# A change to a kernel

A Trainium2 kernel in Tile. Each change is traced through the code before it is run; then its result is given, and at the end why.

## The inputs

From the reference program:

~~~python
D_MODEL = 1024
BATCH = 1
SEQ = 2048
DEPTH = 2
GRID_W = 64
NA_HEADS = 8
NA_HEAD_DIM = 64
NA_WIN_ROWS = 8
NA_WIN_COLS = 16
NA_QBLOCK = 16
NA_KBLOCK = NA_QBLOCK + NA_WIN_COLS
WIDTH_A = NA_HEADS * NA_HEAD_DIM
GLA_HEADS = 4
GLA_DK = 64
GLA_DV = 128
GLA_RANK = 16
GLA_GATE_NORM = 16.0
WIDTH_B = GLA_HEADS * GLA_DV
HGRN_HEADS = 4
HGRN_DIM = 128
WIDTH_C = HGRN_HEADS * HGRN_DIM
SSD_HEADS = 8
SSD_HEAD_DIM = 64
SSD_GROUPS = 2
SSD_STATE = 128
SSD_CONV = 4
SSD_CHUNK = 64
WIDTH_D = SSD_HEADS * SSD_HEAD_DIM
SSD_CONV_CH = WIDTH_D + 2 * SSD_GROUPS * SSD_STATE
CONV_PAD = (SSD_CONV // 2, (SSD_CONV - 1) // 2)
REC_CHUNK = 16
N_EVEN = (DEPTH + 1) // 2
N_ODD = DEPTH // 2
EVEN_SPLITS = (WIDTH_A, WIDTH_A, WIDTH_A, WIDTH_A, GLA_HEADS * GLA_DK, GLA_HEADS * GLA_DK, WIDTH_B, WIDTH_B, GLA_RANK, GLA_RANK)
ODD_SPLITS = (WIDTH_C, WIDTH_C, WIDTH_C, WIDTH_C, WIDTH_C, WIDTH_D, SSD_CONV_CH, SSD_HEADS, SSD_HEADS)
DEEPNORM_ALPHA = (2 * DEPTH) ** 0.25
~~~

The reference program's inputs, by name, type and shape:

~~~text
x: float32 [1, 2048, 1024]
c: float32 [1, 1024]
ada_w: float32 [2, 1024, 3072]
ada_b: float32 [2, 3072]
ln_g: float32 [2, 1024]
ln_b: float32 [2, 1024]
e_w_in: float32 [1, 1024, 3616]
e_rpb: float32 [1, 8, 15, 31]
e_gla_w_up: float32 [1, 2, 16, 256]
e_gla_b: float32 [1, 2, 256]
e_gla_norm_g: float32 [1, 128]
e_w_out: float32 [1, 1024, 1024]
o_w_in: float32 [1, 1024, 4112]
hgrn_lb: float32 [2, 512]
o_hgrn_norm_g: float32 [1, 128]
o_conv_w: float32 [1, 4, 1024]
o_conv_b: float32 [1, 1024]
o_dt_bias: float32 [1, 2, 8]
o_a_log: float32 [1, 2, 8]
o_d_skip: float32 [1, 8]
o_ssm_norm_g: float32 [1, 512]
o_w_out: float32 [1, 1024, 1024]
~~~

## The kernel

This version passes the check below. Parts that the changes do not touch are left out, as marked.

~~~python
import math
from contextlib import ExitStack
import numpy as np
import concourse.bass as bass
import concourse.tile as tile
from concourse import mybir
from concourse._compat import with_exitstack
F32 = mybir.dt.float32
F32R = mybir.dt.float32r
I32 = mybir.dt.int32
AF = mybir.ActivationFunctionType
ALU = mybir.AluOpType
AX = mybir.AxisListType
PSUM = bass.MemoryType.PSUM
DRAM = bass.MemoryType.DRAM
P = 128
S = 2048
D = 1024
# ... lines 19 to 30 left out
def ada_sum(e, pool, wtag, wbufs, atag, csil, ada_w, part):
    nc = e.nc
    acc = pool.tile([P, D], F32, name="acc", tag=atag, bufs=wbufs)
    for d in range(ND):
# ... lines 35 to 38 left out
        else:
            nc.vector.scalar_tensor_tensor(acc, w, csil[:, d:d + 1], acc, ALU.mult, ALU.add)
    return acc
def ada_cols(e, pool, wtag, wbufs, atag, bank, csil, ada_w, b_col, name):
# ... lines 43 to 46 left out
    for part in range(2):
        acc = ada_sum(e, pool, wtag, wbufs, atag, csil, ada_w, part)
        pc = bank("adc")
        for j in range(ND):
            nc.tensor.matmul(pc[:, j:j + 1], acc[:, j * P:(j + 1) * P], e.ones[:, 0:1], start=True, stop=True)
        nc.vector.scalar_tensor_tensor(cols[:, part * ND:(part + 1) * ND], pc[:, :ND], float(part),
                                       bcol[:, part * ND:(part + 1) * ND], ALU.add, ALU.add)
    return cols
def ada_gate(e, pool, wtag, wbufs, atag, bank, csil, ada_w, b_row, name):
    nc = e.nc
    gate = pool.tile([P, D], F32, name="modg")
    nc.sync.dma_start(gate, b_row.broadcast_to([P, D]))
    acc = ada_sum(e, pool, wtag, wbufs, atag, csil, ada_w, 2)
    for j in range(2):
        pg = bank("adg")
        sl = slice(j * 512, (j + 1) * 512)
        nc.tensor.matmul(pg, e.ones, acc[:, sl], start=True, stop=True)
        nc.vector.tensor_tensor(gate[:, sl], pg, gate[:, sl], ALU.add)
    return gate
HALF = S // 2
WMAX = 272
class InProj:
    def __init__(self, e, st, x_dram, cols, w_flat, name):
        tc = e.tc
        self.e, self.x, self.cols, self.w = e, x_dram, cols, w_flat
        self.wp = st.enter_context(tc.tile_pool(name=f"wp{name}", bufs=1, reuse_waits="tile"))
        self.hp = st.enter_context(tc.tile_pool(name=f"hp{name}", bufs=1, reuse_waits="tile"))
        self.sp = st.enter_context(tc.tile_pool(name=f"sp{name}", bufs=1, reuse_waits="tile"))
        self.ps = st.enter_context(tc.tile_pool(name=f"pp{name}", bufs=1, reuse_waits="tile", space=PSUM))
        self.loaded = {}
    def build(self, half):
# ... lines 78 to 80 left out
        for g in range(2):
            r0 = half * HALF + g * 512
            for d0 in range(0, ND, 2):
                xt = self.wp.tile([P, 4, 2 * P], F32, name="xt", tag="wraw", bufs=e.raw_bufs)
                nc.sync.dma_start(xt, self.x[r0:r0 + 512, d0 * P:(d0 + 2) * P].rearrange("(t p) c -> p t c", p=P))
                for d in (d0, d0 + 1):
                    pt = self.ps.tile([P, 512], F32, name="pt", tag="o", bufs=e.o_bufs)
                    for i in range(4):
                        nc.tensor.transpose(pt[:, i * P:(i + 1) * P], xt[:, i, (d - d0) * P:(d - d0 + 1) * P], e.ident)
                    hf = self.sp.tile([P, 512], F32, name="hf", tag="st", bufs=e.st_bufs)
                    nc.vector.tensor_scalar(hf, pt, cols[:, 8 + d:9 + d], cols[:, d:d + 1], ALU.mult, ALU.add)
                    nc.scalar.copy(self.hH[g][:, d, :], hf)
                    nc.gpsimd.tensor_sub(self.hL[g][:, d, :], hf, self.hH[g][:, d, :].bitcast(F32))
    def load(self, u):
# ... lines 95 to 99 left out
        for j in range(2):
# ... lines 101 to 103 left out
            nc.scalar.copy(h[:, sl], raw)
            (nc.vector if e.wl_dve else nc.gpsimd).tensor_sub(l[:, sl], raw, h[:, sl].bitcast(F32))
        return [t.rearrange("p (d n) -> p d n", d=ND) for t in (h, l)]
    def block(self, u, wh, wl, half, g, i):
        e, nc, n = self.e, self.e.nc, u["n"]
        hH, hL = self.hH[g], self.hL[g]
        o = self.ps.tile([P, 512], F32, name="o", tag="o", bufs=e.o_bufs)
        sl = slice(i * P, (i + 1) * P)
        for d in range(ND):
# ... lines 113 to 118 left out
            for m, (a, b) in enumerate(ops):
# ... lines 120 to 135 left out
def ch_evac(e, dsts, funcs, scales, tiles=False):
    nc = e.nc
    def evac(ip, b, t0, o):
# ... lines 139 to 143 left out
        if funcs[b] == AF.Copy and (t0 // 512) % 2:
# ... lines 145 to 148 left out
        else:
            nc.scalar.activation(so, o, funcs[b], scale=scales[b])
        nc.sync.dma_start(dsts[b][:, t0:t0 + 512], st)
    return evac
def tok_evac(e, dst, n, func=AF.Copy, extra=None):
    nc = e.nc
    def evac(ip, t0, o):
        st = ip.sp.tile([P, 512], F32, name="st", tag="st", bufs=e.st_bufs)
        if func == AF.Copy and (t0 // P) % 2:
# ... lines 158 to 166 left out
        nc.sync.dma_start(dst[t0:t0 + P, :], st[:, :256])
        if extra is not None:
            extra(ip, t0, st[:, 256:n])
    return evac
CH = 128
SC = 4
SW = SC * CH
NSEG = S // SW
def view(t, off, dims, p0=0, p1=P):
    a = t[p0:p1]
    return bass.AP(tensor=a.tensor, offset=a.offset + off, ap=[list(a.ap[0])] + [list(d) for d in dims])
class Rec:
    def __init__(self, e, pool, ps, heads, gcol, diag_scale, cd, name):
        self.e, self.pool, self.ps, self.heads, self.gcol = e, pool, ps, heads, gcol
        self.diag_scale, self.name, self.cd, self.od = diag_scale, name, cd, 1 - cd
        dr = e.dram
        self.opart = [[dr.tile([P, SW], F32, name=f"op{name}_{h}_{s}") for s in range(NSEG)] for h in range(len(heads))]
        self.qo = [dr.tile([P, SW], F32, name=f"qb{name}_{s}") for s in range(NSEG)]
        self.uo = [dr.tile([P, SW], F32, name=f"ub{name}_{s}") for s in range(NSEG)]
        self.deco = e.const.tile([P, NSEG * SC], F32, name=f"decb{name}")
        self.ca = None
# ... lines 188 to 246 stand in the diff
                    for c in range(SC):
                        for b in range(2):
                            col = c * CH + b * 64
                            oc = c * CH + (1 - b) * 64
                            nc.tensor.matmul(pt[b * 64:(b + 1) * 64, c, :],
                                             Kp[p0:p0 + k, b * SW + col:b * SW + col + 64],
# ... lines 253 to 259 stand in the diff
            kv = view(Kp, 0, [[2 * s, n2], [1, s]])
            nc.vector.tensor_tensor(kv, kv, view(tcur, toff + nb + 1, [[2, n2], [0, s]]), ALU.mult)
            kv = view(Kp, SW + s, [[2 * s, n2], [1, s]])
            nc.gpsimd.tensor_tensor(kv, kv, view(tcur, toff, [[2, n2], [0, s]]), ALU.mult)
            nc.gpsimd.tensor_tensor(view(T, tnext, [[n2, 2], [1, n2]]),
                                    view(tcur, toff, [[nb, 2], [2, n2]]),
                                    view(tcur, toff + 1, [[nb, 2], [2, n2]]), ALU.mult)
            tcur, toff, nb = T, tnext, n2
            tnext += 2 * n2
        cd, od = self.cd, self.od
        nc.gpsimd.tensor_copy(self.deco[:, sg * SC:(sg + 1) * SC], T[:, toff + (1 - od) * SC:toff + (2 - od) * SC])
        nc.sync.dma_start(self.qo[sg], Q[:, (1 - od) * SW:(2 - od) * SW])
        KT = pool.tile([P, 2, SC, CH], F32, name="KT", tag="KT", bufs=e.kt_bufs)
        for d in range(2):
            pk = self.bank("pk").rearrange("p (c k) -> p c k", c=SC)
            for c in range(SC):
                nc.tensor.transpose(pk[:, c, :], Kp[:, d * SW + c * CH:d * SW + (c + 1) * CH], e.ident)
            if d == 0:
                nc.scalar.copy(KT[:, d], pk)
            else:
                nc.vector.tensor_copy(KT[:, d], pk)
        pus = []
        for d in range(2):
            pu = self.bank("pu").rearrange("p (c v) -> p c v", c=SC)
            for c in range(SC):
                for hi, (p0, k, *_r) in enumerate(heads):
                    nc.tensor.matmul(pu[p0:p0 + k, c, :], KT[:, d, c, p0:p0 + k], v[:, c, hi * CH:(hi + 1) * CH],
                                     start=True, stop=True, tile_position=(0, p0))
            pus.append(pu)
        uo = pool.tile([P, SW], F32, name="uo", tag="uo", bufs=e.oo_bufs)
        nc.scalar.copy(uo, pus[od].rearrange("p c v -> p (c v)"))
        nc.sync.dma_start(self.uo[sg], uo)
        if self.ca is None:
            self.ca = pool.tile([P, CH], F32, name="ca", tag=f"ca{self.name}", bufs=2)
            nc.gpsimd.memset(self.ca, 0.0)
        before = self.scan(pool, "stw", e.stw_bufs, "ca", cd, lambda c: T[:, toff + (1 - cd) * SC + c:][:, :1],
                           lambda c: pus[cd][:, c, :])
# ... lines 297 to 303 stand in the diff
            oo = pool.tile([P, SW], F32, name="oo", tag="uo", bufs=e.oo_bufs)
            nc.scalar.copy(oo, po.rearrange("p c v -> p (c v)"))
            nc.sync.dma_start(self.opart[hi][sg], oo)
    def scan(self, pool, tag, bufs, ctag, d, dec, u):
        nc = self.e.nc
        stw = pool.tile([P, SC - 1, CH], F32, name="stw", tag=tag, bufs=bufs)
        nxt = pool.tile([P, CH], F32, name=ctag, tag=f"ca{self.name}", bufs=2)
        order = list(range(SC)) if d == 0 else list(range(SC - 1, -1, -1))
        st = [getattr(self, ctag)] + [stw[:, x, :] for x in range(SC - 1)] + [nxt]
        before = {}
        for x, c in enumerate(order):
            before[c] = st[x]
# ... lines 316 to 339 stand in the diff
            for c in range(SC):
# ... lines 341 to 358 stand in the diff
        cs = slice(sg * SW, (sg + 1) * SW)
        q = pool.tile([P, SW], F32, name="q", tag="q", bufs=2)
        nc.sync.dma_start(q, q_d[:, cs])
        F = pool.tile([P, 2 * SW], F32, name="F", tag="F", bufs=2)
        Q = pool.tile([P, 2 * SW], F32, name="Q", tag="Q", bufs=e.q_bufs)
        Kp = pool.tile([P, 2 * SW], F32, name="Kp", tag="Kp", bufs=2)
        kd = pool.tile([P, SW], F32, name="kd", tag="kd", bufs=1)
        for d, z in enumerate((zf_d, zb_d)):
            nc.sync.dma_start(Kp[:, d * SW:(d + 1) * SW], z[:, cs])
            nc.sync.dma_start(F[:, (1 - d) * SW:(2 - d) * SW], z[:, cs])
        nc.scalar.activation(Kp, Kp, AF.Sigmoid, scale=-1.0)
        nc.scalar.activation(F, F, AF.Sigmoid)
        nc.vector.tensor_scalar(F, F, ub, lb, ALU.mult, ALU.add)
        nc.vector.tensor_scalar(Kp, Kp, ub, None, ALU.mult)
        nc.gpsimd.tensor_tensor(kd, Kp[:, :SW], Kp[:, SW:], ALU.add)
        nc.vector.tensor_tensor(Q.rearrange("p (a b) -> p a b", a=2), F.rearrange("p (a b) -> p a b", a=2),
                                q.unsqueeze(1).broadcast_to([P, 2, SW]), ALU.mult)
        return q, F, Q, Kp, kd
    return prep
def gla_prep(e, pool, bank, q_d, k_d, lr_d, wup, bcol):
    nc = e.nc
    def prep(sg):
        cs = slice(sg * SW, (sg + 1) * SW)
        q = pool.tile([P, SW], F32, name="q", tag="q", bufs=2)
        nc.sync.dma_start(q, q_d[:, cs])
        F = pool.tile([P, 2 * SW], F32, name="F", tag="F", bufs=2)
        Q = pool.tile([P, 2 * SW], F32, name="Q", tag="Q", bufs=e.q_bufs)
        Kp = pool.tile([P, 2 * SW], F32, name="Kp", tag="Kp", bufs=2)
        kd = pool.tile([P, SW], F32, name="kd", tag="kd", bufs=2)
        nc.sync.dma_start(kd, k_d[:, cs])
        m = Q
        for d in range(2):
            lr = pool.tile([16, SW], F32, name="lr", tag="lr", bufs=1)
            nc.sync.dma_start(lr, lr_d[d, :, cs])
            nc.gpsimd.tensor_copy(Kp[:, d * SW:(d + 1) * SW], kd)
            o = (1 - d) * SW
            pz = bank("pz")
            nc.tensor.matmul(pz, wup[:, d, :], lr, start=True, stop=True)
            nc.vector.tensor_scalar(m[:, o:o + SW], pz, bcol[:, d:d + 1], 0.0, ALU.add, ALU.min)
            nc.scalar.activation(F[:, o:o + SW], pz, AF.Abs, bias=bcol[:, d:d + 1])
        nc.scalar.activation(F, F, AF.Exp, scale=-1.0)
        nc.scalar.activation(F, F, AF.Ln, bias=1.0)
        nc.gpsimd.tensor_tensor(m, m, F, ALU.subtract)
        nc.scalar.activation(F, m, AF.Exp, scale=1.0 / 16.0)
        nc.vector.tensor_tensor(Q.rearrange("p (a b) -> p a b", a=2), F.rearrange("p (a b) -> p a b", a=2),
                                q.unsqueeze(1).broadcast_to([P, 2, SW]), ALU.mult)
        return q, F, Q, Kp, kd
    return prep
def v_loader(e, pool, v_d, n):
    nc = e.nc
    def v_load(sg):
        v = pool.tile([P, SC, n], F32, name="v", tag="v", bufs=e.v_bufs)
        nc.sync.dma_start(v, v_d[sg * SW:(sg + 1) * SW, :].rearrange("(c p) n -> p c n", p=P))
# ... lines 412 to 426 left out
def na_index():
    idx = np.full((P, NA_TAB), -1, np.int64)
    for rg in (0, 1, 3):
        for n in (0, 1, 3):
            off = NA_TOFF[NA_RT[rg], NA_CT[n]]
            for qi in range(P):
                r, c = 8 * rg + qi // 16, 16 * n + qi % 16
                rs = min(max(r - 4, 0), 24)
                cs = min(max(c - 8, 0), 48)
                for kr in range(rs, rs + 8):
                    for kc in range(cs, cs + 16):
                        p = (kr - NA_R0[rg]) * NA_W[n] + kc - NA_C0[n]
                        idx[qi, off + p] = (kr - r + 7) * 31 + (kc - c + 15)
    return idx
def na_block(e, pool, ps, bank, rg, hp, q_d, k_d, v_d, vcol, gate_d, tab_d, y_d):
    nc = e.nc
    nr = NA_NR[rg]
    nb = nr // 4
    ts_ = slice(rg * 512, (rg + 1) * 512)
    k0 = NA_R0[rg] * 64
    rt = NA_RT[rg]
# ... lines 448 to 451 left out
    gate = pool.tile([P, 512], F32, name="nag", tag="nag", bufs=2)
    nc.sync.dma_start(gate, gate_d[:, ts_])
    o0, o1 = NA_TOFF[rt, 0], NA_TOFF[rt, 2] + nr * 24
    tabs = []
    for h in range(2):
        t = pool.tile([P, 1280], F32, name="nat", tag="nat", bufs=2)
        nc.sync.dma_start(t[:, :o1 - o0], tab_d[2 * hp + h, :, o0:o1])
        tabs.append(t)
    vs = pool.tile([P, 4, 4, P], F32, name="nav", tag="nav", bufs=2)
    for n in range(4):
        w = NA_W[n]
        for b in range(nb):
            r = NA_R0[rg] // 4 + b
# ... lines 465 to 470 left out
    nc.scalar.copy(qH, q)
    nc.vector.tensor_sub(qL, q, qH.bitcast(F32))
    nc.scalar.copy(kH[:, :nr * 64], k[:, :nr * 64])
    nc.vector.tensor_sub(kL[:, :nr * 64], k[:, :nr * 64], kH[:, :nr * 64].bitcast(F32))
    kHv, kLv = (t.rearrange("p (r c) -> p r c", c=64) for t in (kH, kL))
    yp = ps.tile([P, 4, P], F32, name="nay", tag="nay", bufs=e.nay_bufs)
    for h in range(2):
        p0 = 64 * h
        sl = slice(p0, p0 + 64)
# ... lines 480 to 482 left out
        for n in range(4):
# ... lines 484 to 486 left out
            sc = bank("nas")
            qs = slice(n * P, (n + 1) * P)
            ks = (slice(0, nr), slice(NA_C0[n], NA_C0[n] + w))
            for m, (a, b) in enumerate(((qH, kHv), (qH, kLv), (qL, kHv))):
                nc.tensor.matmul(sc[:, :nk], a[sl, qs], b[sl, ks[0], ks[1]], start=m == 0, stop=m == 2,
                                 tile_position=(p0, 0))
            p = pool.tile([P, 512], F32, name="nap", tag="nap", bufs=e.nap_bufs)
            nc.vector.tensor_tensor_reduce(p[:, :nk], sc[:, :nk], tabs[h][:, off:off + nk], -1.0, 3.0e38,
                                           ALU.add, ALU.min, mx[:, n:n + 1])
            nc.scalar.activation(p[:, :nk], p[:, :nk], AF.Exp, bias=mx[:, n:n + 1], scale=-1.0,
                                 accum_out=sm[:, n:n + 1])
            pr.append(p)
        nc.vector.reciprocal(sm, sm)
        for n in range(4):
# ... lines 501 to 503 left out
            nc.gpsimd.tensor_tensor(p[:, :nk], p[:, :nk], sm[:, n:n + 1].broadcast_to([P, nk]), ALU.mult)
            pt = ps.tile([P, 4, P], F32, name="napt", tag="napt", bufs=e.napt_bufs)
            for b in range(nb):
                nc.tensor.transpose(pt[:4 * w, b, :], p[:, b * 4 * w:(b + 1) * 4 * w], e.ident)
            pts = pool.tile([P, 4, P], F32, name="napts", tag="napts", bufs=3)
            if n % 2:
                nc.vector.tensor_copy(pts[:4 * w, :nb], pt[:4 * w, :nb])
            else:
                nc.scalar.copy(pts[:4 * w, :nb], pt[:4 * w, :nb])
            for b in range(nb):
                nc.tensor.matmul(yp[sl, n, :], vs[:4 * w, n, b, p0:p0 + 64], pts[:4 * w, b, :],
                                 start=b == 0, stop=b == nb - 1, tile_position=(0, p0))
    yo = pool.tile([P, 512], F32, name="nayo", tag="nayo", bufs=2)
    gv = gate.rearrange("p (r n c) -> p n r c", n=4, c=16)
# ... lines 518 to 520 left out
class OutProj:
    def __init__(self, e, pool, bank, w_dram, gate, lng_d, lnb_d, y_d, x_d, out_d):
        nc = e.nc
        self.e, self.pool, self.bank = e, pool, bank
# ... lines 525 to 527 left out
        for c in range(ND):
            raw = pool.tile([P, D], F32, name="woraw", tag="yr", bufs=2)
            nc.sync.dma_start(raw, w_dram[c * P:(c + 1) * P, :])
            nc.vector.tensor_tensor(raw, raw, gate, ALU.mult)
            nc.scalar.copy(self.wH[:, c], raw)
            nc.gpsimd.tensor_sub(self.wL[:, c], raw, self.wH[:, c].bitcast(F32))
        self.lng = pool.tile([P, D], F32, name="lng")
        nc.sync.dma_start(self.lng, lng_d.broadcast_to([P, D]))
        self.lnb = pool.tile([P, D], F32, name="lnb")
        nc.sync.dma_start(self.lnb, lnb_d.broadcast_to([P, D]))
    def tile(self, t):
        e, nc, pool = self.e, self.e.nc, self.pool
        sl = slice(t * P, (t + 1) * P)
        yr = pool.tile([P, ND, P], F32, name="yr", tag="yr", bufs=2)
        nc.sync.dma_start(yr, self.y[:, sl].rearrange("(c p) t -> p c t", p=P))
        xr = pool.tile([P, D], F32, name="xr", tag="xr", bufs=2)
        nc.sync.dma_start(xr, self.x[sl, :])
        yH = pool.tile([P, ND, P], F32R, name="yH", tag="yH", bufs=e.yh_bufs)
        yL = pool.tile([P, ND, P], F32R, name="yL", tag="yL", bufs=e.yh_bufs)
        nc.scalar.copy(yH, yr)
        nc.vector.tensor_sub(yL, yr, yH.bitcast(F32))
        r = pool.tile([P, D], F32, name="r", tag="r", bufs=2)
        st = pool.tile([P, 2, 6], F32, name="bst", tag="bst", bufs=2)
        for n in range(2):
            ns = slice(n * 512, (n + 1) * 512)
            o = self.bank("oo")
            for c in range(ND):
                for m, (a, b) in enumerate(((yH, self.wH), (yH, self.wL), (yL, self.wH))):
                    nc.tensor.matmul(o, a[:, c, :], b[:, c, ns], start=c == 0 and m == 0, stop=c == ND - 1 and m == 2)
            nc.vector.scalar_tensor_tensor(r[:, ns], xr[:, ns], ALPHA, o, ALU.mult, ALU.add)
            nc.vector.bn_stats(st[:, n], r[:, ns])
        mv = pool.tile([P, 2], F32, name="mv", tag="mv", bufs=2)
        nc.vector.bn_aggr(mv, st)
        rs = pool.tile([P, 2], F32, name="rs", tag="rs", bufs=2)
        nc.gpsimd.tensor_scalar(rs[:, 0:1], mv[:, 1:2], 1e-5, None, ALU.add)
        nc.gpsimd.tensor_tensor(rs[:, 0:1], rs[:, 0:1], e.mhalf[:, 0:1], ALU.pow)
        nc.vector.scalar_tensor_tensor(rs[:, 1:2], mv[:, 0:1], -1.0, rs[:, 0:1], ALU.mult, ALU.mult)
        nc.scalar.activation(r, r, AF.Identity, bias=rs[:, 1:2], scale=rs[:, 0:1])
        nc.vector.tensor_tensor(r, r, self.lng, ALU.mult)
        nc.gpsimd.tensor_tensor(r, r, self.lnb, ALU.add)
        nc.sync.dma_start(self.out[sl, :], r)
NC = S // P
class Ssd:
    def __init__(self, e, gcol, dz, y_d):
        self.e, self.dz, self.y, self.gcol = e, dz, y_d, gcol
# ... lines 573 to 577 left out
    def steps(self, pool, tp, bank, dt_raw, dtb_d, alog_d, dskip_d):
        e, nc = self.e, self.e.nc
        W = NC * 16
        row = pool.tile([P, 16], F32, name="dtrow")
        nc.sync.dma_start(row, dtb_d.broadcast_to([P, 16]))
        nea = pool.tile([P, 16], F32, name="nea")
        nc.sync.dma_start(nea, alog_d.broadcast_to([P, 16]))
# ... lines 585 to 594 left out
        nc.scalar.activation(ab, ab, AF.Exp, scale=-1.0)
# ... lines 596 to 616 left out
        for nm, m, d in (("kf", "gt", 0), ("qf", "le", 0), ("kb", "lt", 1), ("qb", "ge", 1)):
            pt = bank("sp")
# ... lines 619 to 624 left out
        pt = bank("sp")
# ... lines 626 to 628 left out
    def conv(self, pool, bank, sg, xbc, cw, cb):
        e, nc = self.e, self.e.nc
        t0 = sg * SW
        lo, hi = max(t0 - 2, 0), min(t0 + SW + 1, S)
        for i in range(8):
# ... lines 634 to 641 left out
            for k in (1, 2, 3):
                nc.vector.scalar_tensor_tensor(acc, xr[:, k:k + SW], cw[:, i, k:k + 1], acc, ALU.mult, ALU.add)
            nc.scalar.activation(xr[:, 0:SW], acc, AF.Sigmoid)
            nc.vector.tensor_tensor(acc, acc, xr[:, 0:SW], ALU.mult)
            if i >= 4:
                nc.sync.dma_start(self.xc[i - 4][:, t0:t0 + SW], acc)
            if i < 6:
                pt = bank("cvt")
                for c in range(SC):
                    nc.tensor.transpose(pt[:, c * P:(c + 1) * P], acc[:, c * P:(c + 1) * P], e.ident)
                tt = pool.tile([P, SW], F32, name="cvtt", tag="cvt", bufs=1)
                nc.scalar.copy(tt, pt)
                nc.sync.dma_start(self.tok[t0:t0 + SW, i * P:(i + 1) * P].rearrange("(c p) n -> p c n", p=P),
                                  tt.rearrange("p (c n) -> p c n", c=SC))
    def backward(self, c, pool, bank):
        nc = self.e.nc
        if c == NC - 1:
            self.sb = pool.tile([P, 512], F32, name="sb", tag="sb", bufs=2)
            nc.gpsimd.memset(self.sb, 0.0)
        nc.sync.dma_start(self.sbd[c], self.sb)
        if c:
            tk = pool.tile([P, 768], F32, name="tk", tag="tk", bufs=1)
            nc.sync.dma_start(tk, self.tok[c * P:(c + 1) * P, :])
            pu = self.update(c, 1, tk, tk[:, 512:], pool, bank)
            new = pool.tile([P, 512], F32, name="sb", tag="sb", bufs=2)
            self.step(new, self.sb, c, 1, pu)
            self.sb = new
    def update(self, c, d, x, b, pool, bank):
# ... lines 670 to 672 left out
        nc.gpsimd.tensor_tensor(xw, x[:, :512].rearrange("p (h q) -> p h q", h=8),
                                ed[:, c, :].unsqueeze(2).broadcast_to([P, 8, 64]), ALU.mult)
        pu = bank("pu")
# ... lines 676 to 679 left out
    def step(self, new, old, c, d, pu):
        nc = self.e.nc
        h8 = lambda t: t.rearrange("p (h q) -> p h q", h=8)
        dec = self.tot[:, c, d * 8:(d + 1) * 8].unsqueeze(2).broadcast_to([P, 8, 64])
        nc.gpsimd.tensor_tensor(h8(new), h8(old), dec, ALU.mult)
        nc.vector.tensor_tensor(new, new, pu, ALU.add)
    def local(self, c, pool, bank):
# ... lines 687 to 697 left out
        k.sb = pool.tile([P, 512], F32, name="sbl", tag="sbl", bufs=2)
        nc.sync.dma_start(k.sb, self.sbd[c])
        pcb = bank("pcb")
# ... lines 701 to 703 left out
        for g in range(2):
            pd = bank("pd")
            for d, (m1, m2) in enumerate((("gt", "le"), ("lt", "ge"))):
# ... lines 707 to 709 left out
                nc.gpsimd.tensor_tensor(rH, e.tri[m2].unsqueeze(1).broadcast_to([P, 4, P]),
                                        self.aH[:, c, h0:h0 + 4].unsqueeze(2).broadcast_to([P, 4, P]), ALU.mult)
                for h in range(4):
                    nc.scalar.activation(rL[:, h], e.tri[m2], AF.Copy, scale=self.aL[:, c, h0 + h:h0 + h + 1])
# ... lines 714 to 718 left out
            for h in range(4):
                hh = g * 4 + h
                nc.scalar.activation(w[:, h], e.tri["le"], AF.Copy, scale=self.dt[:, c, hh:hh + 1])
                nc.vector.scalar_tensor_tensor(w[:, h], e.tri["ge"], self.dt[:, c, 8 + hh:9 + hh], w[:, h],
                                               ALU.mult, ALU.add)
            nc.vector.tensor_tensor(E, E, pcb[:, g * P:(g + 1) * P].unsqueeze(1).broadcast_to([P, 4, P]), ALU.mult)
            nc.vector.tensor_tensor(w, w, E, ALU.mult)
            k.w.append(w)
    def forward(self, c, pool, bank):
# ... lines 728 to 731 left out
        tk, bc, dz, sb = k.tk, k.bc, k.dz, k.sb
# ... lines 733 to 735 left out
        py = bank("py")
        for hh in range(8):
            nc.tensor.matmul(py[:, hh * 64:(hh + 1) * 64], k.w[hh // 4][:, hh % 4], tk[:, hh * 64:(hh + 1) * 64],
                             start=True, stop=True)
        acc = pool.tile([P, 512], F32, name="yacc", tag="yacc", bufs=2)
        nc.gpsimd.tensor_tensor(h8(acc), h8(tk[:, :512]), self.dskip.unsqueeze(2).broadcast_to([P, 8, 64]), ALU.mult)
        nc.vector.tensor_tensor(acc, py, acc, ALU.add)
        for d, st in ((0, self.sf), (1, sb)):
            po = bank("pin")
            for g in range(2):
                nc.tensor.matmul(po[:, g * 256:(g + 1) * 256], bc[:, 2 + g], st[:, g * 256:(g + 1) * 256],
                                 start=True, stop=True)
            t = pool.tile([P, 512], F32, name="ti", tag="ti", bufs=2)
            eq = self.ed["qf" if d == 0 else "qb"][:, c, :].unsqueeze(2).broadcast_to([P, 8, 64])
            nc.vector.tensor_tensor(h8(t), h8(po), eq, ALU.mult)
            nc.gpsimd.tensor_tensor(acc, acc, t, ALU.add)
        if c < NC - 1:
            pu = self.update(c, 0, tk, tk[:, 512:], pool, bank)
# ... lines 754 to 757 left out
        ss = pool.tile([P, 1], F32, name="sss", tag="sss", bufs=2)
        sq = pool.tile([P, 512], F32, name="ssq", tag="ssq", bufs=1)
        nc.scalar.activation(sq, acc, AF.Square, accum_out=ss)
        nc.gpsimd.tensor_scalar(ss, ss, 1.0 / 512, 1e-6, ALU.mult, ALU.add)
        nc.gpsimd.tensor_tensor(ss, ss, e.mhalf[:, 0:1], ALU.pow)
        nc.scalar.activation(acc, acc, AF.Copy, scale=ss)
        pt = bank("pt")
        for i in range(4):
            nc.tensor.transpose(pt[:, i * P:(i + 1) * P], acc[:, i * P:(i + 1) * P], e.ident)
        yo = pool.tile([P, 4, P], F32, name="syo", tag="syo", bufs=2)
        nc.vector.tensor_tensor(yo, pt.rearrange("p (a b) -> p a b", a=4),
                                self.gcol.unsqueeze(2).broadcast_to([P, 4, P]), ALU.mult)
# ... lines 770 to 796 left out
def unit_layout(w, us):
    parts = []
    for _, _, cols in us:
        parts.append(np.ascontiguousarray(w[:, cols].reshape(ND, P, len(cols)).transpose(1, 0, 2)).reshape(-1))
    return np.concatenate(parts)
TRI = ("gt", "lt", "le", "ge")
@with_exitstack
def trunk(ctx, tc, i, out):
# ... lines 805 to 808 left out
    cp = e.const = ctx.enter_context(tc.tile_pool(name="const", bufs=1, reuse_waits="tile"))
    dr = e.dram = ctx.enter_context(tc.tile_pool(name="dram", bufs=1, space=DRAM))
# ... lines 811 to 814 left out
    e.ident = const("ident", [P, P])
    e.ones = cp.tile([P, P], F32, name="ones")
    nc.vector.memset(e.ones, 1.0)
    e.mhalf = cp.tile([P, 16], F32, name="mhalf")
    nc.gpsimd.memset(e.mhalf, -0.5)
# ... lines 820 to 822 left out
    C = AF.Copy
    def banks(pool, tag, bufs):
        return lambda name: pool.tile([P, 512], F32, name=name, tag=tag, bufs=bufs)
    with tc.tile_pool(name="ada0", bufs=1, reuse_waits="tile") as tp, tc.tile_pool(name="ada0s", bufs=1, space=PSUM, reuse_waits="tile") as tps:
        cols = ada_cols(e, tp, "adw", 8, "acc", banks(tps, "b", 2), csil, i["ada_w"][0], i["ada_bc"][0], "0")
# ... lines 828 to 836 left out
    with ExitStack() as st:
        lp = st.enter_context(tc.tile_pool(name="glac", bufs=1, reuse_waits="tile"))
        e.lmask = lp.tile([P, 5, 32], I32, name="lmask")
        gw = lp.tile([16, 2, 256], F32, name="gw")
        gb = lp.tile([P, 2, 2], F32, name="gb")
        for t, n in ((e.lmask, "lmask"), (gw, "gla_w"), (gb, "gla_b")):
            nc.sync.dma_start(t, i[n])
        ip = InProj(e, st, i["x"], cols, i["e_w"], "e")
        mp = st.enter_context(tc.tile_pool(name="gla", bufs=1, reuse_waits="tile"))
        mps = st.enter_context(tc.tile_pool(name="glaps", bufs=1, space=PSUM, reuse_waits="tile"))
        e.o_bufs, e.rg_bufs, e.rf_bufs, e.q_bufs, e.kt_bufs, e.oo_bufs, e.v_bufs, e.stw_bufs, e.raw_bufs, e.st_bufs = 2, 2, 2, 2, 1, 1, 1, 1, 2, 4
        def lr_extra(d):
            cur = {}
            def extra(ip, t0, col):
                if t0 % 512 == 0:
                    cur[0] = ip.ps.tile([P, 512], F32, name="lrp", tag="o", bufs=e.o_bufs)
                r = (t0 % 512) // P
                nc.tensor.transpose(cur[0][:16, r * P:(r + 1) * P], col, e.ident)
                if r == 3:
                    s = ip.sp.tile([P, 512], F32, name="lrs", tag="st", bufs=e.st_bufs)
                    nc.vector.tensor_copy(s[:16], cur[0][:16])
                    nc.sync.dma_start(lr[d, :, t0 - 384:t0 + 128], s[:16])
            return extra
        for t in range(2):
            U[f"bqk{t}"]["evac"] = ch_evac(e, [bq[t], bk[t]], [C, C], [0.125, 1.0])
            U[f"bv{t}"]["evac"] = tok_evac(e, bv[t], 272, extra=lr_extra(t))
            U[f"av{t}"]["evac"] = tok_evac(e, av[t], 256)
            U[f"bg{t}"]["evac"] = ch_evac(e, bg[2 * t:2 * t + 2], [AF.Silu] * 2, [1.0] * 2)
            U[f"ag{t}"]["evac"] = ch_evac(e, ag[2 * t:2 * t + 2], [AF.Silu] * 2, [1.0] * 2)
            U[f"aq{t}"]["evac"] = ch_evac(e, aq[2 * t:2 * t + 2], [C] * 2, [0.125] * 2, True)
            U[f"ak{t}"]["evac"] = ch_evac(e, ak[2 * t:2 * t + 2], [C] * 2, [1.0] * 2)
        recs = [Rec(e, mp, mps, [(64 * j, 64, bg[2 * t + j], y[512 + (2 * t + j) * P:512 + (2 * t + j + 1) * P])
                                 for j in range(2)], gg, 2.0, 0, f"g{t}") for t in range(2)]
# ... lines 870 to 878 stand in the diff
        for half in range(2):
            ip.head([U["bqk0"], U["bqk1"]], half)
            for nm in ("bv0", "bv1"):
                ip.unit(U[nm], half)
            for sg in (2 * half, 2 * half + 1):
                for t in range(2):
                    recs[t].pass_a(sg, preps[t], vls[t], t)
            if half == 0:
                units("bg0 bg1 ag0 ag1 aq0 ak0 aq1 ak1 av0 av1", 0)
# ... lines 888 to 895 stand in the diff
        mp = st.enter_context(tc.tile_pool(name="na", bufs=1, reuse_waits="tile"))
        mps = st.enter_context(tc.tile_pool(name="naps", bufs=1, space=PSUM, reuse_waits="tile"))
        sbank, obank = banks(mps, "nas", 3), banks(mps, "oo", 2)
        e.nap_bufs, e.napt_bufs, e.nay_bufs, e.yh_bufs = 6, 2, 1, 1
        gate = ada_gate(e, wp, "yr", 2, "r", obank, csil, i["ada_w"][0], i["ada_br"][0], "0")
        op = None
        for rg in (3, 2, 1, 0):
            for hp in range(4):
                na_block(e, mp, mps, sbank, rg, hp, aq[hp], ak[hp], av[hp // 2], (hp % 2) * P, ag[hp], i["na_tab"],
                         y[hp * P:(hp + 1) * P])
            if op is None:
                op = OutProj(e, wp, obank, i["e_w_out"], gate, i["ln_g"][0], i["ln_b"][0], y, i["x"], x1)
            for t in range(4 * rg + 3, 4 * rg - 1, -1):
                op.tile(t)
            if rg == 2:
                cols = ada_cols(e, wp, "yr", 2, "r", obank, csil, i["ada_w"][1], i["ada_bc"][1], "1")
    e.silu_by_sigmoid = True
    U = unit_table(o_units())
    cq, cf, cb_, cg = ([chd(f"c{x}{h}") for h in range(4)] for x in ("q", "f", "b", "g"))
    xbc = [chd(f"xbc{j}") for j in range(8)]
    ci, dz = ([dr.tile([S, 256], F32, name=f"{x}{h}") for h in range(2)] for x in ("ci", "dz"))
# ... lines 917 to 921 left out
    for m in ("gt", "lt"):
        e.trir[m] = cp.tile([P, P], F32R, name=f"r_{m}")
        nc.scalar.copy(e.trir[m], e.tri[m])
    y = dr.tile([D, S], F32, name="yy")
    sp = ctx.enter_context(tc.tile_pool(name="ssdc", bufs=1, reuse_waits="tile"))
    with ExitStack() as st:
        lp = st.enter_context(tc.tile_pool(name="hgrnc", bufs=1, reuse_waits="tile"))
# ... lines 929 to 934 left out
        nc.vector.tensor_tensor(hl, hl, mx.unsqueeze(1).broadcast_to([P, 2, 4]), ALU.subtract)
        nc.scalar.activation(hl, hl, AF.Exp)
        nc.vector.tensor_tensor(mx, hl[:, 0], hl[:, 1], ALU.add)
        nc.vector.reciprocal(mx, mx)
        nc.vector.tensor_tensor(hl, hl, mx.unsqueeze(1).broadcast_to([P, 2, 4]), ALU.mult)
        nc.vector.tensor_tensor(lb, hl[:, 0], hl[:, 1], ALU.add)
        nc.vector.tensor_tensor(lb, lb, hl[:, 0], ALU.subtract)
        nc.vector.tensor_scalar(ub, lb, -1.0, 1.0, ALU.mult, ALU.add)
        cw = lp.tile([P, 8, 4], F32, name="cw")
        cbias = lp.tile([P, 8], F32, name="cbias")
        e.lmask = lp.tile([P, 5, 32], I32, name="lmask")
        for t, n in ((e.lmask, "lmask"), (cw, "conv_w"), (cbias, "conv_b")):
            nc.sync.dma_start(t, i[n])
        ip = InProj(e, st, x1, cols, i["o_w"], "o")
        mp = st.enter_context(tc.tile_pool(name="hgrn", bufs=1, reuse_waits="tile"))
        mps = st.enter_context(tc.tile_pool(name="hgrnps", bufs=1, space=PSUM, reuse_waits="tile"))
        e.o_bufs, e.rg_bufs, e.rf_bufs, e.q_bufs, e.kt_bufs, e.oo_bufs, e.v_bufs, e.stw_bufs, e.raw_bufs, e.st_bufs = 3, 2, 1, 2, 1, 1, 1, 1, 2, 4
        e.cv_bufs = 2
        xbank = banks(mps, "sd", 1)
        def dt_extra(d):
            def extra(ip, t0, col):
                nc.vector.tensor_copy(dt_raw[:, t0 // P, d * 8:(d + 1) * 8], col)
# ... lines 957 to 965 left out
        recs = [Rec(e, mp, mps, [(0, P, cg[h], y[h * P:(h + 1) * P])], hg, 1.0, 1, f"h{h}") for h in range(4)]
        def hgrn(h, half):
            for sg in (2 * half + 1, 2 * half):
                recs[h].pass_a(sg, hgrn_prep(e, mp, cq[h], cf[h], cb_[h], lb[:, h:h + 1], ub[:, h:h + 1]),
                               v_loader(e, mp, ci[h // 2][:, (h % 2) * P:(h % 2 + 1) * P], P), sg % 2)
        sd = Ssd(e, sg_, dz, y[512:1024])
        sd.xwtag = "cvt"
        def conv(sg):
            sd.conv(mp, xbank, sg, xbc, cw, cbias)
        def back(sg):
            for c in range(4 * sg + 3, 4 * sg - 1, -1):
                sd.backward(c, mp, xbank)
        def units(names, half):
            for nm in names.split():
                ip.unit(U[nm], half)
        ip.head([U["ci0"], U["ci1"]], 1)
        for h, nm in enumerate(("qf0 b0", "qf1", "qf2 b1", "qf3")):
            units(nm, 1)
            hgrn(h, 1)
        units("x0 x1 x2 x3", 1)
        conv(3)
        units("g0 g1 dz0 dz1", 1)
        ip.head([U["ci0"], U["ci1"]], 0)
        sd.steps(sp, mp.tile([P, 4, NC, 16], F32, name="dtt", tag="KT", bufs=1), xbank, dt_raw,
                 i["dt_bias"], i["a_log"], i["d_skip"])
        units("qf0 b0", 0)
        hgrn(0, 0)
        units("x0 x1 x2 x3", 0)
        back(3)
        conv(2)
        for h, nm in ((1, "qf1"), (2, "qf2 b1"), (3, "g0 qf3")):
            units(nm, 0)
            hgrn(h, 0)
            back(3 - h)
# ... lines 1000 to 1011 stand in the diff
        mp = st.enter_context(tc.tile_pool(name="ssd2", bufs=1, reuse_waits="tile"))
        mps = st.enter_context(tc.tile_pool(name="ssd2s", bufs=1, space=PSUM, reuse_waits="tile"))
        obank = banks(mps, "oo", 2)
        tags = {"pcb": ("sc", 1), "pd": ("sa", 2), "py": ("sy", 1), "pin": ("si", 2), "pu": ("si", 2), "pt": ("sc", 1)}
        def sbank(name):
            tag, bufs = tags[name]
            return mps.tile([P, 512], F32, name=name, tag=tag, bufs=bufs)
        gate = ada_gate(e, wp, "yr", 2, "r", obank, csil, i["ada_w"][1], i["ada_br"][1], "1")
        e.yh_bufs = 1
        sd.xwtag = "xw"
        op = OutProj(e, wp, obank, i["o_w_out"], gate, i["ln_g"][1], i["ln_b"][1], y, x1, out)
        sd.local(0, mp, sbank)
        for c in range(NC):
            if c + 1 < NC:
                sd.local(c + 1, mp, sbank)
            sd.forward(c, mp, sbank)
            op.tile(c)
def layout(inp):
    f = lambda n: np.ascontiguousarray(inp[n])
    r = {}
    r["x"] = f("x")[0]
    r["c"] = np.ascontiguousarray(f("c")[0].reshape(ND, P).T)
# ... lines 1034 to 1052 left out
    r["conv_b"] = np.ascontiguousarray(f("o_conv_b")[0].reshape(8, P).T)
# ... lines 1054 to 1056 left out
    r["ssm_g"] = np.ascontiguousarray(f("o_ssm_norm_g")[0].reshape(4, P).T)
    r["ident"] = np.eye(P, dtype=np.float32)
    a = np.arange(P)
    t, j = a[:, None], a[None, :]
    for nm, m in (("gt", t > j), ("lt", t < j), ("le", t <= j), ("ge", t >= j)):
# ... lines 1062 to 1068 left out
    r["lmask"] = lm
# ... lines 1070 to 1083 left out
~~~

## The check

Each version is built for the chip and then run in the instruction-level simulator with its race detector on. The run must end, and the outputs must be finite and agree with the reference within bounds. A version can fail by a data race, a semaphore race, a deadlock, NaN or inf, wrong values, a read of memory that it has not written, or a refusal by the build. The simulator fills memory that was never written with NaN and refuses most reads of bytes that still belong to an earlier tile. Tile gives a tile its slot at its first write; tiles of one tag take their slots in the order in which the code first writes them, while other ready work may be reordered; a deadlock over slots is found when the kernel is built.

## Change 1, to the kernel above

~~~diff
--- before.py
+++ after.py
@@ -188,59 +188,61 @@
         self.cb = None
     def bank(self, name):
         return self.ps.tile([P, 512], F32, name=name, tag="rg", bufs=self.e.rg_bufs)
-    def fbank(self):
-        return self.ps.tile([P, 512], F32, name="fine", tag=f"rf{self.par}", bufs=self.e.rf_bufs)
     def blocks(self, lhs, rhs):
-        nc = self.e.nc
-        pts = [self.fbank()[:, :SC * 32].rearrange("p (c i) -> p c i", c=SC) for _ in self.heads]
+        nc, nh = self.e.nc, len(self.heads)
+        slots = 4 // nh
+        if self.slot % slots == 0:
+            self.fine = self.ps.tile([P, slots, nh, SC, 32], F32, name="fine", tag=f"rf{self.par}", bufs=self.e.rf_bufs)
+        pt = self.fine[:, self.slot % slots]
+        self.slot += 1
         for c in range(SC):
             for hi, (p0, k, *_r) in enumerate(self.heads):
                 for b in range(4):
                     col = c * CH + b * 32
-                    nc.tensor.matmul(pts[hi][b * 32:(b + 1) * 32, c, :], lhs(p0, k, col, b), rhs(p0, k, col, b),
+                    nc.tensor.matmul(pt[b * 32:(b + 1) * 32, hi, c, :], lhs(p0, k, col, b), rhs(p0, k, col, b),
                                      start=True, stop=True, tile_position=(p0, b * 32))
-        return pts
+        return pt
     def pass_a(self, sg, prep, v_load, par):
         e, nc, pool, heads = self.e, self.e.nc, self.pool, self.heads
-        self.par = par
+        self.par, self.slot = par, 0
         nh = len(heads)
         q, F, Q, Kp, kd = prep(sg)
         v = v_load(sg)
         T = pool.tile([P, 2 * SW], F32, name="T", tag=f"T{par}", bufs=1)
-        S32 = [pool.tile([P, SC, 32], F32, name="S32", tag=f"S32{par}", bufs=nh) for _ in heads]
-        Sf = [pool.tile([P, SC, CH], F32, name="Sf", tag=f"Sf{par}", bufs=nh) for _ in heads]
+        S32 = pool.tile([P, nh, SC, 32], F32, name="S32", tag=f"S32{par}", bufs=1)
+        Sf = pool.tile([P, nh, SC, CH], F32, name="Sf", tag=f"Sf{par}", bufs=1)
         pt = self.blocks(lambda p0, k, col, b: q[p0:p0 + k, col:col + 32],
                          lambda p0, k, col, b: kd[p0:p0 + k, col:col + 32])
-        for hi in range(nh):
-            nc.scalar.activation(S32[hi], pt[hi], AF.Copy, scale=self.diag_scale)
+        nc.scalar.activation(S32, pt, AF.Copy, scale=self.diag_scale)
         tcur, toff, nb, tnext = F, 0, SW, 0
         for lev in range(7):
             s = 1 << lev
             n2 = nb // 2
             if s <= 16:
-                km = pool.tile([P, SW], F32, name="km", tag=f"km{par}", bufs=1)
-                qm = pool.tile([P, SW], F32, name="qm", tag=f"qm{par}", bufs=1)
+                if lev % 2:
+                    km, qm = F[:, :SW], F[:, SW:]
+                else:
+                    km = pool.tile([P, SW], F32, name="km", tag=f"km{par}", bufs=1)
+                    qm = pool.tile([P, SW], F32, name="qm", tag=f"qm{par}", bufs=1)
                 sel = [[2 * s, SW // (2 * s)], [SW + s, 2], [1, s]]
                 nc.scalar.copy(km.rearrange("p (g h s) -> p g h s", h=2, s=s), view(Kp, 0, sel))
                 nc.vector.tensor_copy(qm.rearrange("p (g h s) -> p g h s", h=2, s=s), view(Q, 0, sel))
                 pt = self.blocks(lambda p0, k, col, b: km[p0:p0 + k, col:col + 32],
                                  lambda p0, k, col, b: qm[p0:p0 + k, col:col + 32])
-                for hi in range(nh):
-                    nc.vector.copy_predicated(S32[hi], e.lmask[:, lev, :].unsqueeze(1).broadcast_to([P, SC, 32]), pt[hi])
+                nc.vector.copy_predicated(S32.rearrange("p h c i -> p (h c) i"),
+                                          e.lmask[:, lev, :].unsqueeze(1).broadcast_to([P, nh * SC, 32]),
+                                          pt.rearrange("p h c i -> p (h c) i"))
                 if s == 16:
-                    for hi in range(nh):
-                        for b in range(4):
-                            nc.gpsimd.tensor_copy(Sf[hi][b * 32:(b + 1) * 32, :, b * 32:(b + 1) * 32],
-                                                  S32[hi][b * 32:(b + 1) * 32])
+                    for b in range(4):
+                        nc.gpsimd.tensor_copy(Sf[b * 32:(b + 1) * 32, :, :, b * 32:(b + 1) * 32],
+                                              S32[b * 32:(b + 1) * 32])
             elif s == 32:
                 pt = self.blocks(lambda p0, k, col, b: Kp[p0:p0 + k, (b % 2) * SW + col:(b % 2) * SW + col + 32],
                                  lambda p0, k, col, b: Q[p0:p0 + k, (1 - b % 2) * SW + col + (32 if b % 2 == 0 else -32):]
                                  [:, :32])
-                for hi in range(nh):
-                    for b in range(4):
-                        sb = b ^ 1
-                        nc.scalar.copy(Sf[hi][b * 32:(b + 1) * 32, :, sb * 32:(sb + 1) * 32],
-                                       pt[hi][b * 32:(b + 1) * 32])
+                for b in range(4):
+                    sb = b ^ 1
+                    nc.scalar.copy(Sf[b * 32:(b + 1) * 32, :, :, sb * 32:(sb + 1) * 32], pt[b * 32:(b + 1) * 32])
             else:
                 for hi, (p0, k, *_r) in enumerate(heads):
                     pt = self.bank("l64")[:, :SC * 64].rearrange("p (c i) -> p c i", c=SC)
@@ -253,7 +255,7 @@
                                              Q[p0:p0 + k, (1 - b) * SW + oc:(1 - b) * SW + oc + 64],
                                              start=True, stop=True, tile_position=(p0, b * 64))
                     for b in range(2):
-                        nc.scalar.copy(Sf[hi][b * 64:(b + 1) * 64, :, (1 - b) * 64:(2 - b) * 64],
+                        nc.scalar.copy(Sf[b * 64:(b + 1) * 64, hi, :, (1 - b) * 64:(2 - b) * 64],
                                        pt[b * 64:(b + 1) * 64])
             qv = view(Q, 0, [[SW + s, 2], [2 * s, n2], [1, s]])
             nc.vector.tensor_tensor(qv, qv, view(tcur, toff + 1, [[nb - 1, 2], [2, n2], [0, s]]), ALU.mult)
@@ -297,7 +299,7 @@
         for hi, (p0, k, *_r) in enumerate(heads):
             po = self.bank("po").rearrange("p (c v) -> p c v", c=SC)
             for c in range(SC):
-                nc.tensor.matmul(po[:, c, :], Sf[hi][:, c, :], v[:, c, hi * CH:(hi + 1) * CH], start=True, stop=False)
+                nc.tensor.matmul(po[:, c, :], Sf[:, hi, c, :], v[:, c, hi * CH:(hi + 1) * CH], start=True, stop=False)
                 qo = (1 - cd) * SW + c * CH
                 nc.tensor.matmul(po[:, c, :], Q[p0:p0 + k, qo:qo + CH], before[c][p0:p0 + k, :],
                                  start=False, stop=True, tile_position=(p0, 0))
@@ -316,24 +318,26 @@
             nc.vector.scalar_tensor_tensor(st[x + 1], st[x], dec(c), u(c), ALU.mult, ALU.add)
         setattr(self, ctag, nxt)
         return before
-    def pass_b(self, sg, pool, bank, tags):
-        e, nc, heads, od = self.e, self.e.nc, self.heads, self.od
-        t0 = sg * SW
+def pass_b(e, recs, sg, pool, bank, tags):
+    nc = e.nc
+    t0 = sg * SW
+    work = []
+    for x, rc in enumerate(recs):
         def tile_(name, shape):
-            tag, bufs = tags[name]
+            tag, bufs = tags[x][name]
             return pool.tile(shape, F32, name=name, tag=tag, bufs=bufs)
         uo = tile_("uol", [P, SC, CH])
-        nc.sync.dma_start(uo, self.uo[sg].rearrange("p (c v) -> p c v", c=SC))
+        nc.sync.dma_start(uo, rc.uo[sg].rearrange("p (c v) -> p c v", c=SC))
         qo = tile_("qol", [P, SW])
-        nc.sync.dma_start(qo, self.qo[sg])
-        if self.cb is None:
-            self.cb = pool.tile([P, CH], F32, name="cb", tag=f"ca{self.name}", bufs=2)
-            nc.gpsimd.memset(self.cb, 0.0)
-        before = self.scan(pool, *tags["stwb"], "cb", od, lambda c: self.deco[:, sg * SC + c:sg * SC + c + 1],
-                           lambda c: uo[:, c, :])
-        for hi, (p0, k, gate, y) in enumerate(heads):
+        nc.sync.dma_start(qo, rc.qo[sg])
+        if rc.cb is None:
+            rc.cb = pool.tile([P, CH], F32, name="cb", tag=f"ca{rc.name}", bufs=2)
+            nc.gpsimd.memset(rc.cb, 0.0)
+        before = rc.scan(pool, *tags[x]["stwb"], "cb", rc.od, lambda c: rc.deco[:, sg * SC + c:sg * SC + c + 1],
+                         lambda c: uo[:, c, :])
+        for hi, (p0, k, gate, y) in enumerate(rc.heads):
             op = tile_("opl", [P, SC, CH])
-            nc.sync.dma_start(op, self.opart[hi][sg].rearrange("p (c v) -> p c v", c=SC))
+            nc.sync.dma_start(op, rc.opart[hi][sg].rearrange("p (c v) -> p c v", c=SC))
             gt = tile_("gt", [P, SW])
             nc.sync.dma_start(gt, gate[:, t0:t0 + SW])
             po = bank("pob").rearrange("p (c v) -> p c v", c=SC)
@@ -341,18 +345,20 @@
                 nc.tensor.matmul(po[:, c, :], qo[p0:p0 + k, c * CH:(c + 1) * CH], before[c][p0:p0 + k, :],
                                  start=True, stop=True, tile_position=(p0, 0))
             nc.vector.tensor_tensor(op, po, op, ALU.add)
-            ss = pool.tile([P, SC], F32, name="ss", tag="ss", bufs=2)
-            sq = tile_("sq", [P, CH])
-            for c in range(SC):
-                nc.scalar.activation(sq, op[:, c, :], AF.Square, accum_out=ss[:, c:c + 1])
-            nc.gpsimd.tensor_scalar(ss, ss, 1.0 / CH, 1e-6, ALU.mult, ALU.add)
-            nc.gpsimd.tensor_tensor(ss, ss, e.mhalf[:, :SC], ALU.pow)
-            nc.gpsimd.tensor_tensor(op, op, ss.unsqueeze(2).broadcast_to([P, SC, CH]), ALU.mult)
-            py = bank("pyb")
-            for c in range(SC):
-                nc.tensor.transpose(py[:, c * CH:(c + 1) * CH], op[:, c, :], e.ident)
-            nc.vector.scalar_tensor_tensor(gt, py, self.gcol, gt, ALU.mult, ALU.mult)
-            nc.sync.dma_start(y[:, t0:t0 + SW], gt)
+            work.append((rc, tile_, op, gt, y))
+    for rc, tile_, op, gt, y in work:
+        ss = pool.tile([P, SC], F32, name="ss", tag="ss", bufs=4)
+        sq = tile_("sq", [P, CH])
+        for c in range(SC):
+            nc.scalar.activation(sq, op[:, c, :], AF.Square, accum_out=ss[:, c:c + 1])
+        nc.gpsimd.tensor_scalar(ss, ss, 1.0 / CH, 1e-6, ALU.mult, ALU.add)
+        nc.gpsimd.tensor_tensor(ss, ss, e.mhalf[:, :SC], ALU.pow)
+        nc.gpsimd.tensor_tensor(op, op, ss.unsqueeze(2).broadcast_to([P, SC, CH]), ALU.mult)
+        py = bank("pyb")
+        for c in range(SC):
+            nc.tensor.transpose(py[:, c * CH:(c + 1) * CH], op[:, c, :], e.ident)
+        nc.vector.scalar_tensor_tensor(gt, py, rc.gcol, gt, ALU.mult, ALU.mult)
+        nc.sync.dma_start(y[:, t0:t0 + SW], gt)
 def hgrn_prep(e, pool, q_d, zf_d, zb_d, lb, ub):
     nc = e.nc
     def prep(sg):
@@ -870,9 +876,9 @@
         preps = [gla_prep(e, mp, recs[t].bank, bq[t], bk[t], lr, gw[:, :, t * P:(t + 1) * P], gb[:, t, :])
                  for t in range(2)]
         vls = [v_loader(e, mp, bv[t], 256) for t in range(2)]
-        btags = {"uol": ("km0", 1), "qol": ("km1", 1), "stwb": ("T0", 1), "opl": ("F", 2), "gt": ("Q", 2), "sq": ("T1", 1)}
-        def bbank(name):
-            return mps.tile([P, 512], F32, name=name, tag="rf0" if name == "pob" else "rf1", bufs=2)
+        btags = [{"uol": (f"T{t}", 1), "qol": (f"km{t}", 1), "stwb": (f"qm{t}", 1), "sq": (f"S32{t}", 1),
+                  "opl": (("F", "Kp")[t], 2), "gt": (("Q", "kd")[t], 2)} for t in range(2)]
+        bbank = banks(mps, "rg", 2)
         def units(names, half):
             for nm in names.split():
                 ip.unit(U[nm], half)
@@ -888,8 +894,7 @@
                 continue
             units("bg0 bg1 aq0", 1)
             for sg, nms in ((3, "ak0 aq1"), (2, "ak1 av0"), (1, "av1 ag0"), (0, "ag1")):
-                for t in range(2):
-                    recs[t].pass_b(sg, mp, bbank, btags)
+                pass_b(e, recs, sg, mp, bbank, btags)
                 units(nms, 1)
     with ExitStack() as st:
         wp = st.enter_context(tc.tile_pool(name="po0", bufs=1, reuse_waits="tile"))
@@ -1000,12 +1005,11 @@
             if h < 3:
                 conv(2 - h)
         units("g1", 0)
-        btags = {"uol": ("T0", 1), "qol": ("T1", 1), "stwb": ("km0", 1), "opl": ("F", 2), "gt": ("Q", 2), "sq": ("km1", 1)}
-        def bbank(name):
-            return mps.tile([P, 512], F32, name=name, tag="rg", bufs=2)
+        btags = [{"uol": (f"T{t}", 1), "qol": (f"km{t}", 1), "stwb": (f"qm{t}", 1), "sq": (f"S32{t}", 1),
+                  "opl": (("F", "Kp")[t], 2), "gt": ("Q", 2)} for t in range(2)]
         for sg, nms in ((0, "dz0"), (1, ""), (2, "dz1"), (3, "")):
-            for h in range(4):
-                recs[h].pass_b(sg, mp, bbank, btags)
+            for h in (0, 2):
+                pass_b(e, recs[h:h + 2], sg, mp, banks(mps, "rg", 2), btags)
             units(nms, 0)
     with ExitStack() as st:
         wp = st.enter_context(tc.tile_pool(name="po1", bufs=1, reuse_waits="tile"))
~~~

### Trace

1. The hunks, in order.
- `fbank` goes. `blocks` now takes one PSUM tile `fine` of shape `[P, slots, nh, SC, 32]`, tag `rf{par}`, and hands out one slot per call through `self.slot`.
- The matmul in `blocks` writes `pt[b*32:(b+1)*32, hi, c, :]`, so all heads write into one tile.
- `pass_a`: `self.slot = 0`; `S32` and `Sf` become one tile each with a head axis, `bufs=1`; the Copy, `copy_predicated` and the `Sf` copies cover all heads at once; odd levels use the halves of `F` as `km`, `qm`.
- The `l64` copy and the `po` matmul index `Sf[.., hi, ..]`.
- `pass_b` becomes a function over several recs, with a first loop (loads, scan, `pob`) and a second loop (norm, `pyb`, store); `ss` gets `bufs=4`.
- GLA: `btags` per rec, `bbank` on tag `rg`, one `pass_b` call per segment.
- HGRN: `btags` per rec, `pass_b` over pairs `recs[0:2]`, `recs[2:4]`.

2. Size of `fine`. GLA has `nh = 2`, so `slots = 2`: 2 × 2 × 4 × 32 = 512 fp32, 2 KiB, one bank. HGRN has `nh = 1`, `slots = 4`: 4 × 1 × 4 × 32 = 512 again. The tags and `rf_bufs` are those of `fbank`. GLA banks: `o` 2, `rg` 2, `rf0` 2, `rf1` 2, total 8. HGRN: `o` 3, `rg` 2, `rf0` 1, `rf1` 1, `sd` 1, total 8. Both fit.

3. Slot sequence. `blocks` is called 7 times a pass: the diagonal, levels 0 to 4, and `s == 32`. In GLA, calls 0, 2, 4, 6 open a new `fine`; calls 1, 3, 5 use columns 256 to 511 of the previous one. In HGRN, calls 0 and 4 open a tile. Every matmul has `start=True, stop=True`, which clears bits and leaves data, and nothing accumulates. The reader of slot 0 and the matmuls of slot 1 share a bank on two engines; Tile serializes such a pair within one tensor. That costs time only.

4. Do the two GLA heads now collide in one bank? The heads are `(64 * j, 64, ...)`, so `p0` is 0 and 64 and `k` is 64. The matmul carries `tile_position=(p0, b * 32)`, so the heads are different row tiles. The first call, `c = 0`, runs as follows.
- `hi = 0`, `b = 0..3`: row tile 0, partitions 0-31 up to 96-127, columns 0 to 31 of `fine`.
- `hi = 1`, `b = 0..3`: row tile 64, the same four quadrants, columns 128 to 159 of the same bank.
- `c = 1`, `hi = 0`: row tile 0 again, columns 32 to 63; the alternation goes on to `c = 3`, `hi = 1`, columns 224 to 255.

The write of `hi = 1, b = 0` follows that of `hi = 0, b = 0` by four instructions, in the same bank and quadrant 0, with nothing between them but matmuls. The Trainium skill, "PSUM — Partial Sum Buffer", states that different row tiles may not access one bank at the same time, that software must synchronise them, and that two such writes into one bank and quadrant raise the collision error at four or more fp32 columns; these write 32. The Trainium skill, "TensorE: Matmul & The Clock Gate", states that matmuls start and end in program order but that those on different row groups run concurrently, a few nanoseconds apart. Order of completion therefore does not keep the writes apart. Tile gives two TensorE instructions queue order only, and the byte ranges are disjoint, so no data dependency adds a wait. The passing code closed this with `pts = [self.fbank()... for _ in self.heads]`, one live tile and so one bank per head. That line is removed. The suspicion stands: an unordered PSUM bank conflict in the first `blocks` call of `recs[0].pass_a(0, ...)`. In HGRN `p0` is always 0, a single row tile, and the conflict does not arise.

5. `F` as `km`, `qm`. `tcur` starts as `F`. Level 0 reads it in the `qv`, `kv` and `T` products and ends with `tcur, toff, nb = T, tnext, n2`. From level 1 on `view(tcur, ...)` is `T`, so `F` is dead when levels 1 and 3 overwrite it. The writes wait on the level 0 reads as write after read on one tile. `sel` at `s = 2` is 128 × 2 × 2 = 512 elements, all of each half, so the matmuls read only fresh bytes.

6. Merged operands. `S32` is written whole by the Copy of `pt`, shape `[P, nh, 4, 32]`, contiguous. In GLA `copy_predicated` sees `[P, 8, 32]` on all three operands with one PSUM input. The `gpsimd` copy moves SBUF to SBUF; its destination has steps 512, 128, 1, three free dims. `Sf` coverage per head: diagonal blocks at `s == 16`, blocks `b ^ 1` at `s == 32`, the 64-wide blocks at `s == 64`, all 128 columns before the `po` matmul. Tag sizes: `nh` slots of one head become one slot of `nh` heads, equal bytes.

7. Slots in GLA `pass_b`. Rec 0 holds two `op` on `F` (2 slots) and two `gt` on `Q` (2); rec 1 holds two on `Kp` (2) and two on `kd` (`bufs=2` in `gla_prep`). All four of each stay live into the second loop and each has a slot. `rg` has 2 slots for four `pob` then four `pyb`; each `pob` is released by its add, which needs only its own `op` load. Each `pyb` is released by the product into `gt`. No cycle forms. `uo` on `T{t}`, `qo` on `km{t}` and `stw` (1536 bytes) on `qm{t}` (2048) are distinct and fit. `sq` is 512 bytes on `S32{t}`; its second tile waits only on earlier ScalarE work.

8. Slots in HGRN `pass_b`. Two recs, one head each: `gt` takes both `Q` slots, `op` one of `F` and one of `Kp`. The next call waits for the stores of `gt`, which depend on nothing later. `S32{t}` is 512 bytes here, equal to `sq`.

9. Closures. `tile_` reads `x` late: in the second loop every stored `tile_` sees the last `x`, which is 1, so all `sq` go to `S321`. `sq` is write-only scratch with one slot, which serializes ScalarE work that is already in order. The lambdas on `rc` and `uo` are called inside `scan`, in their own trip. The `pob` matmuls of different heads go to separate `bank("pob")` tiles, so the row tiles stay apart there.

10. Weighing. Steps 2, 3 and 5 to 9 close: space, slots, coverage and values hold. Step 4 does not close. The conflict is in the instruction stream on every schedule and comes in the first GLA pass, before any `pass_b`. Whether the build or the race detector reports it first is not settled by the printed lines; the nature of the fault is two unordered accesses to one PSUM bank, so the forecast is a data race.

Verdict before the run: it fails with a data race (chance of passing: 14 in 100).

### Result

The version failed with a data race.

~~~text
PsumBankConflict: PSUM bank conflict (core 0): PE WRITE(fine_1187) and the earlier PE WRITE(fine_1187) both use PSUM bank 4, partitions 0-31, and nothing orders them: the earlier instruction is PE instruction #297 and engine PE is only synchronized with PE instructions through #248. PSUM collision: two Tensor Engine matmuls from different row tiles (stationary operands at SBUF partitions 0 and 64, tiling mode 64x32) write the same PSUM bank quadrant (partitions 0-31 and 0-31) without ordering. The PE array runs different row tiles of one tiling mode concurrently; on trn2 this is NRT error 1004 (PSUM_COLLISION) at 4 or more fp32 columns per matmul and silently wrong sums at 1-2 columns.
Prior Instruction I-1188 :  PE Matmult wait:S[DMAHW5_49]>=96 out=[dt.float32@fine_1187_set:[[512, 32], [1, 32]]] in=[dt.float32@kd_1161_set:[[512, 64], [1, 32]], dt.float32@q_1156_set:[[512, 64], [1, 32]]] start_tensor_calc=True stop_tensor_calc=True tile_size=(64, 32) tile_position=(0, 0) 
Current Instruction I-1192 :  PE Matmult out=[dt.float32@fine_1187_set+128:[[512, 32], [1, 32]]] in=[dt.float32@kd_1161_set+32768:[[512, 64], [1, 32]], dt.float32@q_1156_set+32768:[[512, 64], [1, 32]]] start_tensor_calc=True stop_tensor_calc=True tile_size=(64, 32) tile_position=(64, 0) 
~~~

## Trying a fix

Step 4 found it: I-1188 (row tile 0) and I-1192 (row tile 64, offset +128) write quadrant 0 of bank 4, both in `fine_1187`, unordered. Each head needs its own bank; widening `fine` supplies that and keeps the merged tiles.

~~~diff
--- before.py
+++ after.py
@@ -191,8 +191,9 @@
     def blocks(self, lhs, rhs):
         nc, nh = self.e.nc, len(self.heads)
-        slots = 4 // nh
+        slots = 4
         if self.slot % slots == 0:
-            self.fine = self.ps.tile([P, slots, nh, SC, 32], F32, name="fine", tag=f"rf{self.par}", bufs=self.e.rf_bufs)
-        pt = self.fine[:, self.slot % slots]
+            self.fine = self.ps.tile([P, nh, slots, SC, 32], F32, name="fine", tag=f"rf{self.par}",
+                                     bufs=self.e.rf_bufs // nh)
+        pt = self.fine[:, :, self.slot % slots]
         self.slot += 1
         for c in range(SC):
@@ -230,7 +231,7 @@
                 pt = self.blocks(lambda p0, k, col, b: km[p0:p0 + k, col:col + 32],
                                  lambda p0, k, col, b: qm[p0:p0 + k, col:col + 32])
-                nc.vector.copy_predicated(S32.rearrange("p h c i -> p (h c) i"),
-                                          e.lmask[:, lev, :].unsqueeze(1).broadcast_to([P, nh * SC, 32]),
-                                          pt.rearrange("p h c i -> p (h c) i"))
+                for hi in range(nh):
+                    nc.vector.copy_predicated(S32[:, hi], e.lmask[:, lev, :].unsqueeze(1).broadcast_to([P, SC, 32]),
+                                              pt[:, hi])
                 if s == 16:
                     for b in range(4):
~~~

Each head has 4 x 4 x 32 = 512 fp32, exactly one bank, so row tiles 0 and 64 no longer share one. GLA spends two banks per `rf` tag in one slot, total still 8; HGRN stays at 8. New risks are a two-bank tile and ScalarE reads across both banks. The head stride is now 512, hence the split `copy_predicated`. A fault in the untested `pass_b` could still show. Chance of passing: 77 in 100.

The patched version passed the check.

The pass confirms that a bank per head removes the conflict and that a two-bank `fine` builds, fits and is read across banks; it was not run on a chip. It tests the `F` and `pass_b` hunks only together. The patch cures the fault. It gives up the `copy_predicated` merged over heads and, in GLA, a second live `fine` tile per tag.

## Why change 1 failed

The deciding rule is in the Trainium skill, "PSUM — Partial Sum Buffer": different row tiles may not access one bank at the same time, and software must synchronise them. Before the change, one live tile per head kept the two row tiles in separate banks. A chip would be harmed: that page reports error 1004 at four or more fp32 columns per matmul, and these write 32.

The trace in hindsight. Step 4 decided it and named the pair that the run reports. Steps 7 and 8 place `sq` on `S32{t}`; step 9 corrects this, since the late-bound `x` sends every `sq` to `S321`. The result settles the doubt in step 10: the simulator's race detector reported the conflict, not the build. In the patched version the GLA slot sequence of step 3 becomes that of HGRN, with calls 0 and 4 opening a tile, and the merged `copy_predicated` of step 6 is split by head. Its pass agrees with the `F` reuse of step 5 and the `pass_b` slots and closures of steps 7 to 9, though no run tested them alone. Step 4 rested on printed lines only; the bank totals of step 2 assume that the left-out lines open no further PSUM tag.

To carry over. When a change merges per-head PSUM tiles into one tile, check the `tile_position` row of each matmul that writes it. Matmuls from different row tiles of one tiling mode that write the same bank and quadrant need separate banks, or a wait or an explicit drain between them.
